# Moving the eviction of the expert output rows from VectorE to ScalarE in the MoE item loops

A Trainium2 kernel in raw Bass, reviewed for correctness before it was run.

## The reference

~~~python
import jax
import jax.numpy as jnp
from jax import lax
import numpy as np
D_MODEL = 1024
BATCH = 1
SEQ = 1024
DEPTH = 2
DEC_BATCH = 8
DEC_SEQ = 8
PAST_LEN = 8192
PAGE_SIZE = 128
N_BRANCH = 4
D_BRANCH = D_MODEL // N_BRANCH
N_GROUPS = 4
GROUP_DIM = D_BRANCH // N_GROUPS
CONV_A_W = 3
CONV_B_W = 31
POOL_WINDOWS = (2, 4, 8, 16)
POOL_MAX = 16
CHUNK = 128
D_PLE = 256
D_FF = 2816
N_EXPERTS = 8
TOP_K = 2
D_FF_EXPERT = 3584
N_DENSE = (DEPTH + 1) // 2
N_MOE = DEPTH // 2
EPS = 1e-6
OFF_A_H = 0
OFF_A_B = OFF_A_H + D_BRANCH
OFF_A_C = OFF_A_B + D_BRANCH
OFF_CF_A = OFF_A_C + D_BRANCH
OFF_CF_B = OFF_CF_A + D_BRANCH
OFF_POOL = OFF_CF_B + D_BRANCH
OFF_U = OFF_POOL + D_BRANCH
OFF_V = OFF_U + D_BRANCH
OFF_GATE = OFF_V + D_BRANCH
IN_COLS = OFF_GATE + N_BRANCH * D_MODEL
kernel_name = 'gated_conv_pool_sgu_hybrid_step'
def _rmsnorm(x, g):
    xf = x.astype(jnp.float32)
    y = xf * lax.rsqrt(jnp.mean(xf * xf, axis=-1, keepdims=True) + EPS)
    return (y * g.astype(jnp.float32)).astype(x.dtype)
def _layernorm(x, g, b):
    xf = x.astype(jnp.float32)
    xc = xf - jnp.mean(xf, axis=-1, keepdims=True)
    var = jnp.mean(xc * xc, axis=-1, keepdims=True)
    y = xc * lax.rsqrt(var + EPS) * g.astype(jnp.float32) + b.astype(jnp.float32)
    return y.astype(x.dtype)
def _cols(z, off):
    return z[..., off:off + D_BRANCH]
def _causal_depthwise_conv(x, buf, w):
    width, ch = w.shape
    xp = jnp.concatenate([buf.astype(x.dtype), x], axis=1)
    y = lax.conv_general_dilated(xp, w.astype(x.dtype)[:, None, :], window_strides=(1,), padding='VALID',
                                 dimension_numbers=('NWC', 'WIO', 'NWC'), feature_group_count=ch)
    return y, xp[:, xp.shape[1] - (width - 1):]
def _multiscale_pool(z, buf, pos0, w_pool, scale):
    n, seq, _ = z.shape
    zp = jnp.concatenate([buf.astype(z.dtype), z], axis=1)
    zf = zp.astype(jnp.float32).reshape(n, seq + POOL_MAX - 1, N_GROUPS, GROUP_DIM)
    cs = jnp.concatenate([jnp.zeros_like(zf[:, :1]), jnp.cumsum(zf, axis=1)], axis=1)
    top = cs[:, POOL_MAX:]
    pos = pos0 + jnp.arange(seq)
    means = []
    for g, w in enumerate(POOL_WINDOWS):
        s = top[:, :, g] - cs[:, POOL_MAX - w:POOL_MAX - w + seq, g]
        cnt = jnp.minimum(w, pos + 1).astype(jnp.float32)[None, :, None]
        means.append(s / cnt)
    pooled = jnp.stack(means, axis=2) - zf[:, POOL_MAX - 1:]
    y = jnp.einsum('blgc,gcd->blgd', pooled.astype(z.dtype), w_pool).reshape(n, seq, D_BRANCH)
    return y * scale, zp[:, zp.shape[1] - (POOL_MAX - 1):]
def _chunk_sgu(u, v, ws, bs):
    n, seq, _ = v.shape
    n_chunks = -(-seq // CHUNK)
    pad = n_chunks * CHUNK - seq
    vp = jnp.pad(v, ((0, 0), (0, pad), (0, 0))).reshape(n, n_chunks, CHUNK, N_GROUPS, GROUP_DIM)
    mask = jnp.tril(jnp.ones((CHUNK, CHUNK), dtype=bool))
    wm = jnp.where(mask, ws, 0).astype(v.dtype)
    s = jnp.einsum('gts,bnsgc->bntgc', wm, vp) + bs.T[:, :, None].astype(v.dtype)
    s = s.reshape(n, n_chunks * CHUNK, D_BRANCH)[:, :seq]
    last = ((seq - 1) // CHUNK) * CHUNK
    return u * s, v[:, last:]
def _swiglu(x, wg, wu, wd):
    h = jax.nn.silu(jnp.einsum('bld,df->blf', x, wg)) * jnp.einsum('bld,df->blf', x, wu)
    return jnp.einsum('blf,fd->bld', h, wd)
def _moe_swiglu(x, w_router, wg, wu, wd):
    shp = x.shape
    xt = x.reshape(-1, D_MODEL)
    logits = jnp.dot(xt.astype(jnp.float32), w_router.astype(jnp.float32))
    top_v, top_i = lax.top_k(logits, TOP_K)
    top_w = jax.nn.softmax(top_v, axis=-1)
    flat_e = top_i.reshape(-1)
    order = jnp.argsort(flat_e)
    tok = order // TOP_K
    xs = xt[tok]
    sizes = jnp.bincount(flat_e, length=N_EXPERTS).astype(jnp.int32)
    h = jax.nn.silu(lax.ragged_dot(xs, wg, sizes)) * lax.ragged_dot(xs, wu, sizes)
    ys = lax.ragged_dot(h, wd, sizes) * top_w.reshape(-1)[order][:, None].astype(x.dtype)
    y = jnp.zeros_like(xt).at[tok].add(ys)
    return y.reshape(shp)
def _trunk(x, p, buf_a, buf_b, buf_pool, pos0, W):
    n, seq, _ = x.shape
    if buf_a is None:
        buf_a = jnp.zeros((DEPTH, n, CONV_A_W - 1, D_BRANCH), x.dtype)
        buf_b = jnp.zeros((DEPTH, n, CONV_B_W - 1, D_BRANCH), x.dtype)
        buf_pool = jnp.zeros((DEPTH, n, POOL_MAX - 1, D_BRANCH), x.dtype)
    new_a, new_b, new_pool, new_v = [], [], [], []
    for i in range(DEPTH):
        xn = _rmsnorm(x, W['norm_mix_g'][i])
        z = jnp.einsum('bld,dk->blk', xn, W['w_in'][i])
        za = _cols(z, OFF_A_C) * _cols(z, OFF_A_H)
        ya, st_a = _causal_depthwise_conv(za, buf_a[i], W['conv_a_w'][i])
        br_a = _cols(z, OFF_A_B) * ya
        glu = _cols(z, OFF_CF_A) * jax.nn.sigmoid(_cols(z, OFF_CF_B))
        yb, st_b = _causal_depthwise_conv(glu, buf_b[i], W['conv_b_w'][i])
        br_b = jax.nn.silu(_layernorm(yb + W['conv_b_bias'][i], W['conv_b_ln_g'][i], W['conv_b_ln_b'][i]))
        br_c, st_p = _multiscale_pool(_cols(z, OFF_POOL), buf_pool[i], pos0, W['pool_w'][i], W['pool_scale'][i])
        v = _layernorm(_cols(z, OFF_V), W['sgu_ln_g'][i], W['sgu_ln_b'][i])
        br_d, st_v = _chunk_sgu(_cols(z, OFF_U), v, W['sgu_w'][i], W['sgu_b'][i])
        branches = jnp.stack([br_a, br_b, br_c, br_d], axis=2)
        proj = jnp.einsum('blic,icd->blid', branches, W['w_branch'][i])
        gates = jax.nn.sigmoid(z[..., OFF_GATE:].reshape(n, seq, N_BRANCH, D_MODEL))
        mixed = jnp.sum(gates * proj, axis=2)
        x = x + jnp.einsum('bld,de->ble', mixed, W['w_out'][i])
        xn = _rmsnorm(x, W['norm_ffn_g'][i])
        j = i // 2
        if i % 2 == 0:
            f = _swiglu(xn, W['ffn_w_gate'][j], W['ffn_w_up'][j], W['ffn_w_down'][j])
        else:
            f = _moe_swiglu(xn, W['router_w'][j], W['moe_w_gate'][j], W['moe_w_up'][j], W['moe_w_down'][j])
        x = x + f
        g = jax.nn.sigmoid(jnp.einsum('bld,de->ble', _rmsnorm(x, W['norm_ple_g'][i]), W['ple_w_gate'][i]))
        x = x + g * jnp.einsum('blp,pd->bld', p[i], W['ple_w_proj'][i])
        new_a.append(st_a)
        new_b.append(st_b)
        new_pool.append(st_p)
        new_v.append(st_v)
    y = _rmsnorm(x, W['final_norm_g'])
    return y, jnp.stack(new_a), jnp.stack(new_b), jnp.stack(new_pool), jnp.stack(new_v)
def setup_inputs(seed: int = 0) -> dict:
    key = jax.random.key(seed)
    ks = iter(jax.random.split(key, 48))
    def nrm(shape, scale=1.0):
        return jax.random.normal(next(ks), shape, jnp.float32) * scale
    def gain(shape):
        return 1.0 + 0.05 * nrm(shape)
    return {
        'x_prompt': nrm((BATCH, SEQ, D_MODEL)),
        'x_sample': nrm((DEC_BATCH, DEC_SEQ, D_MODEL)),
        'state_conv_a': nrm((DEPTH, DEC_BATCH, CONV_A_W - 1, D_BRANCH)),
        'state_conv_b': nrm((DEPTH, DEC_BATCH, CONV_B_W - 1, D_BRANCH)),
        'state_pool': nrm((DEPTH, DEC_BATCH, POOL_MAX - 1, D_BRANCH)),
        'p_prompt': nrm((DEPTH, BATCH, SEQ, D_PLE)),
        'p_sample': nrm((DEPTH, DEC_BATCH, DEC_SEQ, D_PLE)),
        'norm_mix_g': gain((DEPTH, D_MODEL)),
        'w_in': nrm((DEPTH, D_MODEL, IN_COLS), D_MODEL ** -0.5),
        'conv_a_w': nrm((DEPTH, CONV_A_W, D_BRANCH), CONV_A_W ** -0.5),
        'conv_b_w': nrm((DEPTH, CONV_B_W, D_BRANCH), CONV_B_W ** -0.5),
        'conv_b_bias': nrm((DEPTH, D_BRANCH), 0.02),
        'conv_b_ln_g': gain((DEPTH, D_BRANCH)),
        'conv_b_ln_b': nrm((DEPTH, D_BRANCH), 0.02),
        'pool_w': nrm((DEPTH, N_GROUPS, GROUP_DIM, GROUP_DIM), GROUP_DIM ** -0.5),
        'pool_scale': gain((DEPTH, D_BRANCH)),
        'sgu_ln_g': gain((DEPTH, D_BRANCH)),
        'sgu_ln_b': nrm((DEPTH, D_BRANCH), 0.02),
        'sgu_w': nrm((DEPTH, N_GROUPS, CHUNK, CHUNK), CHUNK ** -0.5),
        'sgu_b': gain((DEPTH, N_GROUPS, CHUNK)),
        'w_branch': nrm((DEPTH, N_BRANCH, D_BRANCH, D_MODEL), D_BRANCH ** -0.5),
        'w_out': nrm((DEPTH, D_MODEL, D_MODEL), D_MODEL ** -0.5),
        'norm_ffn_g': gain((DEPTH, D_MODEL)),
        'ffn_w_gate': nrm((N_DENSE, D_MODEL, D_FF), D_MODEL ** -0.5),
        'ffn_w_up': nrm((N_DENSE, D_MODEL, D_FF), D_MODEL ** -0.5),
        'ffn_w_down': nrm((N_DENSE, D_FF, D_MODEL), D_FF ** -0.5),
        'router_w': nrm((N_MOE, D_MODEL, N_EXPERTS), D_MODEL ** -0.5),
        'moe_w_gate': nrm((N_MOE, N_EXPERTS, D_MODEL, D_FF_EXPERT), D_MODEL ** -0.5),
        'moe_w_up': nrm((N_MOE, N_EXPERTS, D_MODEL, D_FF_EXPERT), D_MODEL ** -0.5),
        'moe_w_down': nrm((N_MOE, N_EXPERTS, D_FF_EXPERT, D_MODEL), D_FF_EXPERT ** -0.5),
        'norm_ple_g': gain((DEPTH, D_MODEL)),
        'ple_w_gate': nrm((DEPTH, D_MODEL, D_MODEL), D_MODEL ** -0.5),
        'ple_w_proj': nrm((DEPTH, D_PLE, D_MODEL), D_PLE ** -0.5),
        'final_norm_g': gain((D_MODEL,)),
    }
def reference(x_prompt, x_sample, state_conv_a, state_conv_b, state_pool, p_prompt, p_sample,
              norm_mix_g, w_in, conv_a_w, conv_b_w, conv_b_bias, conv_b_ln_g, conv_b_ln_b,
              pool_w, pool_scale, sgu_ln_g, sgu_ln_b, sgu_w, sgu_b, w_branch, w_out,
              norm_ffn_g, ffn_w_gate, ffn_w_up, ffn_w_down, router_w, moe_w_gate, moe_w_up, moe_w_down,
              norm_ple_g, ple_w_gate, ple_w_proj, final_norm_g):
    W = {
        'norm_mix_g': norm_mix_g, 'w_in': w_in, 'conv_a_w': conv_a_w, 'conv_b_w': conv_b_w,
        'conv_b_bias': conv_b_bias, 'conv_b_ln_g': conv_b_ln_g, 'conv_b_ln_b': conv_b_ln_b,
        'pool_w': pool_w, 'pool_scale': pool_scale, 'sgu_ln_g': sgu_ln_g, 'sgu_ln_b': sgu_ln_b,
        'sgu_w': sgu_w, 'sgu_b': sgu_b, 'w_branch': w_branch, 'w_out': w_out,
        'norm_ffn_g': norm_ffn_g, 'ffn_w_gate': ffn_w_gate, 'ffn_w_up': ffn_w_up, 'ffn_w_down': ffn_w_down,
        'router_w': router_w, 'moe_w_gate': moe_w_gate, 'moe_w_up': moe_w_up, 'moe_w_down': moe_w_down,
        'norm_ple_g': norm_ple_g, 'ple_w_gate': ple_w_gate, 'ple_w_proj': ple_w_proj,
        'final_norm_g': final_norm_g,
    }
    y_prompt, a_p, b_p, pool_p, v_p = _trunk(x_prompt, p_prompt, None, None, None, 0, W)
    y_sample, a_s, b_s, pool_s, v_s = _trunk(x_sample, p_sample, state_conv_a, state_conv_b, state_pool,
                                             PAST_LEN, W)
    return (y_prompt, y_sample, a_p, b_p, pool_p, v_p, a_s, b_s, pool_s, v_s)
_drawn_inputs = setup_inputs
def setup_inputs(seed=0):
    import zlib
    import numpy as np
    out = dict(_drawn_inputs(seed))
    spreads = {}
    factors = {'conv_b_bias': 2.92, 'conv_b_ln_b': 4.911, 'sgu_ln_b': 2.915, 'norm_ple_g': 3.63}
    for name, (base, spread) in spreads.items():
        noise = np.random.default_rng([zlib.crc32(name.encode()), seed]).standard_normal(out[name].shape)
        drawn = base * np.exp(spread * noise) if base else spread * noise
        out[name] = jnp.asarray(drawn.astype(out[name].dtype))
    for name, factor in factors.items():
        out[name] = (out[name] * factor).astype(out[name].dtype)
    return out
~~~

## The kernel before

This version passed the check below.

Parts that the change does not touch are left out, as marked.

~~~python
from contextlib import ExitStack, contextmanager
import concourse.bass as bass
from concourse import mybir
F32 = mybir.dt.float32
F32R = mybir.dt.float32r
I32 = mybir.dt.int32
U32 = mybir.dt.uint32
ALU = mybir.AluOpType
ACT = mybir.ActivationFunctionType
AXX = mybir.AxisListType.X
P = 128
D = 1024
KC = D // P
DEPTH = 2
SEQ = 1024
NSEQ, DSEQ = 8, 8
NTOK = SEQ + NSEQ * DSEQ
NT = -(-NTOK // P)
DB = 256
DFF = 2816
NE = 8
DFE = 3584
EPS = 1e-6
BLOCKS = ((0, 384), (384, 384), (768, 320))
GROUPS = 4
WINDOWS = (2, 4, 8, 16)
POOL_MAX = max(WINDOWS)
OFF_H, OFF_AB, OFF_AC, OFF_CFA, OFF_CFB, OFF_POOL, OFF_U, OFF_V, OFF_GATE = (DB * i for i in range(9))
BR_A, BR_B, BR_C, BR_D = range(4)
CAP = 336
EXTRA = -(-NTOK // CAP) - 1
PAIRS = 2 * NTOK
SLOTS = NE + PAIRS // CAP
FFN_GROUPS = DFF // 256
MOE_GROUPS = DFE // 256
XBLK = ((0, 128), (128, 128), (256, CAP - 256))
SIZES = tuple(range(232, CAP + 1, 8))
LIST = SLOTS + 2
L_EXPERT, L_ROW, L_SIZE, L_NUM = (LIST * i for i in range(4))
RAW, HL, BANKS, LOOK = 2, 4, 6, 3
OUTS = 6
GATHERS = 3
LEAF = 99
# ... lines 44 to 92 left out
def build(nc, A, O):
    es = ExitStack()
    sem = lambda name: es.enter_context(nc.semaphore(name))
# ... lines 96 to 107 left out
    XHI = sb("XHI", [P, KC, NTOK], F32R)
    XLO = sb("XLO", [P, KC, NTOK], F32R)
    WRAW = [sb(f"WRAW{i}", [P, 2048]) for i in range(RAW)]
    WHI_RING = sb("WHI", [P, HL, KC, P], F32R)
    WLO_RING = sb("WLO", [P, HL, KC, P], F32R)
    WHI = [WHI_RING[:, i] for i in range(HL)]
    WLO = [WLO_RING[:, i] for i in range(HL)]
    RSTD = sb("RSTD", [P, NTOK])
    T = [sb(f"T{i}", [P, 384]) for i in range(4)]
    IDF = sb("IDF", [P, P])
    IDR = sb("IDR", [P, P], F32R)
    TRIL = sb("TRIL", [P, P])
    ONES = sb("ONES", [P, P])
    PAR = sb("PAR", [P, 4 * 38 + 7 * KC])
    RTOK = sb("RTOK", [P, NT])
    EPSC = sb("EPSC", [P, 1])
    WIN = sb("WIN", [P, 2])
    WINV = sb("WINV", [P, 2])
    FIXT = sb("FIXT", [P, 2, 16])
    PH = place[0]
    END = nc.sbuf_usable_end
    XHF, XLF = XHI[:].bitcast(F32), XLO[:].bitcast(F32)
    MIXED = at("MIXED", [P, KC, NTOK], F32, PH)
    MLO = at("MLO", [P, KC, NTOK], F32R, PH)
    MHI = at("MHI", [P, KC, NTOK], F32R, PH + 34816)
# ... lines 133 to 144 left out
    V, SWRAW, BDRAW, WT, BD, BIAS, LNG, LNB, ST, PRS, NRS, BNS, MV, VR = sub.values()
    PA, PB, PC = 2, 30, 15
    WA, WB, WC = (p + SEQ + NSEQ * (p + DSEQ) for p in (PA, PB, PC))
    AR1 = PH + 34816
    GLU = at("GLU", [P, 2, WB], F32, AR1)
    SQB = at("SQB", [P, 2, NTOK], F32, AR1)
    up = lambda size: -(-size // 32) * 32
    YB = at("YB", [P, 2, NTOK], F32, AR1 + up(2 * WB * 4))
    AR2 = AR1 + up(2 * WB * 4) + 2 * NTOK * 4
    UB = at("UB", [P, 2, NTOK], F32, AR2)
    ZA = at("ZA", [P, 2, WA], F32, AR2)
    YA = at("YA", [P, 2, NTOK], F32, AR2 + up(2 * WA * 4))
    ZP = at("ZP", [P, 2, WC], F32, AR2)
    YP = at("YP", [P, 2, NTOK], F32, AR2 + up(2 * WC * 4))
    KEEP = at("KEEP", [P, 272], F32, PH + 72896)
    assert AR2 + up(2 * WC * 4) + 2 * NTOK * 4 <= PH + 72896
    XIN = at("XIN", [P, NT, D], F32, PH + 32768)
    SQS = at("SQS", [P, NTOK], F32, PH + 69632)
    PWR = [at(f"PWR{i}", [P, 2, P], F32, PH + 73984 + 1024 * i) for i in range(2)]
    PWL = [at(f"PWL{i}", [P, 2, P], F32R, PH + 73984 + 1024 * i) for i in range(2)]
    PWH = [at(f"PWH{i}", [P, 2, P], F32R, PH + 76032 + 1024 * i) for i in range(2)]
    halves_at = lambda name, low, high: tuple(at(name + x, [P, 2, NTOK], F32R, off) for x, off in (("HI", high), ("LO", low)))
    U_SPLIT = halves_at("U", AR2, AR2 + 2 * NTOK * 4)
    YA_SPLIT = halves_at("YA", AR2 + up(2 * WA * 4), AR2)
    YB_SPLIT = halves_at("YB", AR1 + up(2 * WB * 4), AR1)
    YP_SPLIT = halves_at("YP", AR2 + up(2 * WC * 4), AR2)
    assert AR2 + 4 * NTOK * 4 <= PH + 72896
    OUTST = at("OUTST", [120, DB], F32, PH + 78080)
    PBD = at("PBD", [P, 2, P], F32, PH + 78080 + 1024)
    assert PH + 78080 + 2048 <= END, (PH, END)
    ACC = at("ACC", [P, KC, NTOK], F32, PH)
    HHI = [at(f"HHI{i}", [P, 2, NTOK], F32R, PH + 34816 + 17408 * i) for i in range(2)]
    HLO = [at(f"HLO{i}", [P, 2, NTOK], F32R, PH + 34816 + 17408 * i + 8704) for i in range(2)]
    GS = at("GS", [P, 2, NTOK], F32, PH + 69632)
    XNEW = at("XNEW", [P, KC, NTOK], F32, PH)
    PTOK = at("PTOK", [P, NT, DB], F32, PH + 52224)
    PT = at("PT", [P, 2, NTOK], F32, PH + 34816)
    P_SPLIT = [halves_at("PT", PH + 34816, PH + 43520), halves_at("PTM", PH + 37888, PH + 46592)]
    PTS = [PT, at("PTM", [P, 2, NTOK], F32, PH + 37888)]
    PTILE = [at(f"PTILE{j}", [P, DB], F32, off) for j, off in enumerate(
        [names["RSTD"] + 1024 * i for i in range(4)] + [names["T2"] + 1024 * i for i in range(3)] + [PH + 78080, PH + 79104])]
    YOUT = [at(f"YOUT{i}", [P, D], F32, PH + 34816 + 4096 * i) for i in range(OUTS)]
# ... lines 187 to 194 left out
    XG = mo("XG", [P, 3, D])
    XSH = mo("XSH", [P, KC, CAP], F32R)
    XSL = mo("XSL", [P, KC, CAP], F32R)
    EHI = [mo(f"EHI{i}", [P, 2, CAP], F32R) for i in range(2)]
    ELO = [mo(f"ELO{i}", [P, 2, CAP], F32R) for i in range(2)]
    EG = mo("EG", [P, 2, CAP])
    EACC = mo("EACC", [P, KC, CAP])
    YT = [mo(f"YT{i}", [P, D]) for i in range(2)]
    YT.append(at("YT2", [P, D], F32, PH + 69632))
    LG = mo("LG", [P, NT, NE])
    MX = mo("MX", [P, NT, NE])
    IX = mo("IX", [P, NT, NE], U32)
    IXF = mo("IXF", [P, NT, NE])
    OH = [mo(f"OH{i}", [P, NT, NE]) for i in range(2)]
    SS = mo("SS", [P, NT, NE])
    CS = mo("CS", [P, NT, NE])
    TM = mo("TM", [P, NT, NE])
    POSF = mo("POSF", [P, 2, NT])
    POSI = mo("POSI", [P, 2, NT], I32)
    TW = mo("TW", [P, 2, NT])
    CNT = mo("CNT", [P, NE])
    BASE = at("BASE", [P, NE], F32, PH + 80000)
    ITEMS = mo("ITEMS", [1, 4 * LIST], I32)
    assert o[0] <= PH + 69632, o[0] - PH
    NJ = NE * (EXTRA + 1)
    lo = PH + 73984 + 4096
    XF = [at(f"XF{i}", [P, KC, P], F32, PH + 4096 * i) for i in range(7)]
    LGT = at("LGT", [2 * NE, NTOK], F32, PH + 28672)
    MASK = at("MASK", [P, CAP], F32, lo)
    IDT = at("IDT", [P, NT, 4], I32, PH + 80128)
    LPICK = at("LPICK", [SLOTS, 3, NJ], F32, PH + 33024)
    LSEL = at("LSEL", [SLOTS, NJ], F32, PH + 33408)
    LDIAG = at("LDIAG", [SLOTS, 3, SLOTS], F32, PH + 33536)
    assert 28672 + 4 * NTOK <= 33024 and 12 * SLOTS <= 256 and 4 * NJ <= 128
    IDX = at("IDX", [P, len(XBLK), 4], I32, PH + 80288)
    SCRAP = at("SCRAP", [P, 1], F32, PH + 80352)
    assert PH + 80356 <= END
    o = [PH + 73984]
    RWS = mo("RWS", [P, KC, 2 * NE], F32R)
    RW = mo("RW", [P, KC, NE])
    IOT = mo("IOT", [P, NE])
    RANKS = mo("RANKS", [P, CAP])
    TRIS = mo("TRIS", [P, P])
    TWIN = mo("TWIN", [2 * NE, NE])
    C0 = mo("C0", [P, NT])
    IDS = mo("IDS", [P, len(XBLK)], I32)
    CAPS = mo("CAPS", [P, EXTRA])
    LEVEL = mo("LEVEL", [SLOTS, len(SIZES) - 1])
    SLI = mo("SLI", [SLOTS, 1])
    DESC = mo("DESC", [P, NE])
    FIRST = mo("FIRST", [P, NE])
    KEY = mo("KEY", [P, 4])
    FIRST_EXPERT = mo("FIRST_EXPERT", [1, 1], I32)
    LROW = mo("LROW", [SLOTS, 6, NJ])
    LOUT = mo("LOUT", [SLOTS, 4])
    assert o[0] <= lo
    LCMP = at("LCMP", [SLOTS, NJ, len(SIZES) - 1], F32, lo)
    ROWT = [at(f"ROWT{i}", [P, D], F32, off) for i, off in enumerate(
        [PH + 33792 + 4096 * i for i in range(3)] + [PH + 47232 + 4096 * i for i in range(4)] + [PH + 69632, names["RSTD"]])]
    YG = [[at(f"YG{i}{k}", [P, D], F32, PH + 8192 * i + 4096 * k) for k in range(2)] for i in range(GATHERS)]
    DG = at("DG", [P, 2, NT, P], F32, PH + 24576)
    TC = [at(f"TC{i}", [P, KC, P], F32, off) for i, off in enumerate((PH + 33792, PH + 57984))]
    assert 8192 * GATHERS <= 24576 and NT <= 9
    assert lo + 1920 <= PH + 80000 <= END - 4 * NE
    XR = nc.dram_tensor("token_rows", [NTOK, D], F32).ap()
    XS = nc.dram_tensor("sorted_tokens", [PAIRS + CAP, 4], I32).ap()
    YS = nc.dram_tensor("expert_rows", [PAIRS + CAP, D], F32).ap()
    PS = es.enter_context(nc.psum_tensor("PS", [P, 8, 512], F32))
    S = {n: sem(n) for n in (
        "raw_ready0", "raw_ready1", "folded", "hi_ready", "lo_ready", "pw_ready0", "pw_ready1", "pw_hi", "pw_lo",
        "mm_done", "evicted", "misc_done", "misc_free", "act_req", "act_done", "split_req", "split_hi", "split_done",
        "dve_own", "act_own", "pool_own", "consts", "x_loaded0", "x_loaded1", "x_loaded2", "weighted", "logits_ready", "places_ready", "rtok_ready", "squares_added", "par_loaded", "prs_loaded", "sgu_zeroed", "st_loaded", "sgu_loaded", "pbd_loaded",
        "diag_ready", "sq_ready", "sgu_weights", "v_ready", "br_a", "br_b", "br_c", "br_d", "yb_ready", "lnsq_ready", "pooled",
        "stage_full", "stage_out", *(f"outputs{i}" for i in range(OUTS)), "tok_ready", "p_loaded0", "p_loaded1", "p_ready", "mixed_ready", "rows_ready", "act_scaled", "xf_ready", "idx_ready", "first_known", "rw_split",
        "counts_ready", "items_ready", "scattered", "xg_ready", "xg_used", "xs_ready", "ys_full", "ys_out", *(f"gathered{i}" for i in range(GATHERS)), "gather_used", "combined",
        "xnew_ready", "y_full", "v_out", "par_ready", "rw_loaded", "nrs_loaded", "rtok_clear", "row_squares", "scale_ready", "ids_ready", "mask_ready", "list_ready", "rows_written", "squared", "summed", "sums_taken", "weights_ready", "spacer")}
    mix_l = lambda l: [("col", l)] * 4 + [("col", l)] * 4 + [("col", l)] * 3 + [("col", l)] * 4 + [("col", l)] * 1 + [("col", l)] * 8
    ffn_l = [("col", 2)] * 2 + [("col", 2), ("col", 2), ("row", None)] * (FFN_GROUPS - 1) + [("row", None)]
    kinds = mix_l(0) + [("col", None)] * 4 + ffn_l + [("col", 4)] * 4 + mix_l(1) + [("col", None)] * 4 + [("col", 5)] * 4
    item_kinds = [("col", None)] * 2 + [("col", None), ("col", None), ("row", None)] * (MOE_GROUPS - 1) + [("row", None)]
    T_MOE = 24 + 4 + len(ffn_l) + 4 + 24 + 4
    T_PLE = 24 + 4 + len(ffn_l)
# ... lines 277 to 279 left out
    R_CB, R_CA, R_BIAS, R_LG, R_LB, R_PS = 0, 31, 34, 35, 36, 37
    def raw_view(t, half, kind):
        if kind == "col":
            return WRAW[t][:].rearrange("p (k n) -> p k n", k=KC)[:, :, half * P:(half + 1) * P]
        return WRAW[t][:, half * 1024:(half + 1) * 1024].rearrange("p (k n) -> p k n", k=KC)
# ... lines 285 to 304 left out
    FFN_LOOP, MOE_LOOP = (FFN_GROUPS - 3) // 2, (MOE_GROUPS - 4) // 2
    assert FFN_GROUPS % 2 == 1 and MOE_GROUPS % 2 == 0
    Q_FFN = 3 * KC + 6 + 12 + 48 + 18 + 48 + 6 + 48 + 48 + 24
    Q_LAST_DOWN = Q_FFN + 12 + 36 * (FFN_GROUPS - 1)
    W_FFN = 3 * KC + KC + 3 * KC
    W_LAST_DOWN = W_FFN + 6 * FFN_GROUPS
    W_MIX1 = W_FFN + 6 * FFN_GROUPS + 3 * KC + 3 * KC
    MERGE_EARLY = (AR2 - (PH + 34816)) // (NTOK * 4)
    W_MOE = W_MIX1 + 3 * KC + KC + 3 * KC
    Q_MIX1 = Q_LAST_DOWN + 24 + 48 + 6 + 12 + 48 + 18 + 48 + 6 + 48 + 48
    def ffn_schedule(n, loops):
        steps = list(groups(n))
        return steps[:1], steps[1:5], steps[1 + 4 * loops:]
    def spacer(eng):
        eng.sem_inc(S["spacer"], 1)
    def load_p(q, tiles, l):
# ... lines 321 to 326 left out
    def _(sp):
# ... lines 328 to 350 left out
        for l in range(DEPTH):
# ... lines 352 to 370 left out
            if l == 0:
                wg, wu, wd = (A[n][0] for n in ("ffn_w_gate", "ffn_w_up", "ffn_w_down"))
                wdr = wd.rearrange("(f p) n -> p f n", p=P)
                def step(kind, g, i=0):
                    if kind == "GU":
                        load(cols(wg, i * 512 + g * DB))
# ... lines 377 to 389 left out
            else:
# ... lines 391 to 393 left out
                NF = DFE // P
# ... lines 395 to 399 left out
                tile.n = before
                sp.wait_ge(S["items_ready"], 1)
                extras = sp.value_load(ITEMS[0:1, L_NUM:L_NUM + 1], min_val=0, max_val=SLOTS - NE)
                n_items = extras + NE
                with sp.Fori(0, SLOTS) as it:
                    with sp.If(it < n_items):
                        e = sp.value_load(ITEMS[0:1, bass.ds(it, 1)], min_val=0, max_val=NE - 1)
                        st = looped([tile], it, {tile: len(item_kinds)})
                        def step(kind, g, i=0):
                            if kind == "GU":
                                load(wg[:, bass.ds(e * KC, KC), bass.ds(i * 512 + g * DB, DB)])
# ... lines 411 to 432 left out
    def _(g):
# ... lines 434 to 521 left out
        for c, (r0, n) in enumerate(XBLK):
            g.indirect_dma_start(XG[0:n, c, :], None, XR[0:NTOK, :], bass.IndirectOffsetOnAxis(ap=IDS[0:n, c:c + 1], axis=0)).then_inc(S["xg_ready"], 16)
        g.wait_ge(S["pool_own"], 3)
        for j, (r0, n) in enumerate(XBLK):
            g.dma_start(XS[PAIRS + r0:PAIRS + r0 + n, :], IDT[0:n, j, :]).then_inc(S["scattered"], 16)
        g.wait_ge(S["places_ready"], 1)
        for j in range(NT):
            n = tokens(j)
            for k in range(2):
                g.indirect_dma_start(XS[0:PAIRS, :], bass.IndirectOffsetOnAxis(ap=POSI[0:n, k, j:j + 1], axis=0), IDT[0:n, j, :],
                                     None).then_inc(S["scattered"], 16)
        g.wait_ge(S["scattered"], 16 * (len(XBLK) + 2 * NT))
        g.wait_ge(S["items_ready"], 1)
        extras = g.value_load(ITEMS[0:1, L_NUM:L_NUM + 1], min_val=0, max_val=SLOTS - NE)
        n_items = extras + NE
        load_p(g, PTILE, 1)
        with g.Fori(0, SLOTS) as it:
            with g.If(it < n_items):
                row = g.value_load(ITEMS[0:1, bass.ds(it + L_ROW + 2, 1)], min_val=0, max_val=PAIRS)
                g.wait_ge(S["xg_ready"], it * 48 + 48)
                spacer(g)
                for j, (r0, n) in enumerate(XBLK):
                    g.dma_start(IDX[0:n, j, :], XS[bass.ds(row + r0, n), :]).then_inc(S["idx_ready"], 16)
                g.wait_ge(S["idx_ready"], it * 48 + 48)
                spacer(g)
                g.wait_ge(S["xg_used"], it + 1)
                spacer(g)
                for j, (r0, n) in enumerate(XBLK):
                    g.indirect_dma_start(XG[0:n, j, :], None, XR[0:NTOK, :], bass.IndirectOffsetOnAxis(ap=IDX[0:n, j, 0:1], axis=0)
                                         ).then_inc(S["xg_ready"], 16)
        tile.terms.append((n_items, len(item_kinds)))
        fold(), fold()
        g.wait_ge(S["ys_out"], n_items * 48 + 48)
        spacer(g)
        for j in range(NT):
            n = tokens(j)
            if j >= GATHERS:
                g.wait_ge(S["gather_used"], j - GATHERS + 1)
            for k in range(2):
                g.indirect_dma_start(YG[j % GATHERS][k][0:n, :], None, YS[0:PAIRS, :],
                                     bass.IndirectOffsetOnAxis(ap=POSI[0:n, k, j:j + 1], axis=0)).then_inc(S[f"gathered{j % GATHERS}"], 16)
        for _ in range(2):
            fold()
    @block.tensor
    def _(pe):
# ... lines 567 to 573 left out
        def misc_bank():
            wait(pe, S["misc_free"], m.before(1))
            if m.terms:
                spacer(pe)
# ... lines 578 to 702 left out
        for l in range(DEPTH):
# ... lines 704 to 796 left out
            if l == 0:
                hs = Count()
                def step(kind, g, first=False):
                    if kind == "GU":
                        for u in range(4):
# ... lines 802 to 821 left out
            else:
# ... lines 823 to 865 left out
                for j in range(2, 4):
                    rows(j)
                pe.wait_ge(S["counts_ready"], 1)
                b = misc_bank()
                flat = lambda t: t.rearrange("p j e -> p (j e)")
# ... lines 871 to 884 left out
                pe.addr_align(256, offset=0, max_nops=0)
                pe.wait_ge(S["items_ready"], 1)
                extras = pe.value_load(ITEMS[0:1, L_NUM:L_NUM + 1], min_val=0, max_val=SLOTS - NE)
                hs = Count()
# ... lines 889 to 892 left out
                def prepare(k):
# ... lines 894 to 896 left out
                    ins.then_inc(m.next(), 1)
                def item_out(j):
                    r0, n = XBLK[j]
                    if j == 0:
# ... lines 901 to 943 left out
                with nc.body("pe_further", valid_engines=[pe.engine]):
                    with pe.Fori(0, SLOTS - NE) as it:
                        with pe.If(it < extras):
                            st = looped(cs, it, per)
                            q_item = q.at(q.n)
                            pe.wait_ge(S["xg_ready"], it * 48 + 48)
                            for k in range(KC):
                                prepare(k)
# ... lines 952 to 994 left out
                size = nc.alloc_registers("pe_size", engines=[pe.engine])
                def load_size(place):
                    nc.regs_mov(size, pe.value_load(ITEMS[0:1, bass.ds(place + L_SIZE, 1)], min_val=0, max_val=len(SIZES) - 1))
                load_size(extras)
# ... lines 999 to 1009 left out
                with nc.body("item_first", valid_engines=[pe.engine]):
                    m.n -= KC
                    pe.wait_ge(S["xg_ready"], extras * 48 + 48)
                    spacer(pe)
                    prepare(0)
# ... lines 1015 to 1023 left out
                with nc.body("item_second", valid_engines=[pe.engine]):
# ... lines 1025 to 1044 left out
                    for rows in SIZES:
                        for c, n0 in zip(cs, here):
                            c.n = n0
                        with nc.body(f"item_{rows}", valid_engines=[pe.engine]):
                            def fetch_next(d):
                                if d == 0:
                                    pe.wait_ge(S["xg_ready"], place * 48 + 96)
                                prepare(d)
                            left = {}
# ... lines 1054 to 1082 left out
                for j in range(NT):
                    n = tokens(j)
                    pe.wait_ge(S[f"gathered{j % GATHERS}"], 32 * (j // GATHERS + 1))
                    for h in range(2):
                        b = open_bank()
# ... lines 1088 to 1116 left out
    def _(act):
# ... lines 1118 to 1121 left out
        def convert(misc=False):
# ... lines 1123 to 1126 left out
            if norm is not None and here:
                if half == 0:
# ... lines 1129 to 1131 left out
                    for k in range(KC):
                        act.activation(w[:, k, :], w[:, k, :], ACT.Copy, scale=gain(norm)[:, k:k + 1]).then_inc(scaled.next(), 1)
                    act.wait_ge(scaled.sem, scaled.at(scaled.n))
            elif norm is not None:
# ... lines 1136 to 1140 left out
            if misc:
                act.wait_ge(S["misc_done"], m.at(m.n))
            elif q.n:
                act.wait_ge(S["mm_done"], q.at(q.n))
            act.activation(WHI[halves.n % HL][:], raw_view(tile % RAW, half, kind), ACT.Copy).then_inc(halves.next(), 1)
        def serve(f):
            act.wait_ge(S["act_req"], req.at(req.n + 1))
# ... lines 1148 to 1164 left out
        def split_pw():
            act.wait_ge(S[f"pw_ready{pw.n % 2}"], 16 * (pw.n // 2 + 1))
            act.activation(PWH[pw.n % 2][:], PWR[pw.n % 2][:], ACT.Copy).then_inc(S["pw_hi"], 1)
            pw.n += 1
        pw_loads, pw = Count(), Count()
# ... lines 1170 to 1205 left out
        for t0, n in BLOCKS:
            for c in range(KC):
                act.wait_ge(S["mm_done"], q.n + 1)
                act.activation(XHI[:, c, t0:t0 + n], PS[:, q.n % BANKS, 0:n], ACT.Copy).then_inc(split.next(), 1)
                q.n += 1
        m.n += 2
# ... lines 1212 to 1222 left out
        for l in range(DEPTH):
# ... lines 1224 to 1269 left out
            def merge_high(d):
                act.wait_ge(S["split_req"], split.at(split.n + 1))
                act.activation(MHI[:, d, :], MIXED[:, d, :], ACT.Copy).then_inc(split.next(), 1)
            sigmoid_steps(wb[BR_C], None, after=lambda d: merge_high(d) if d < MERGE_EARLY else None)
            act.wait_ge(S["mm_done"], q.at(q.n))
# ... lines 1275 to 1284 left out
            if l == 0:
                m.n += 3
                def step(kind, g, last=False):
                    if kind == "GU":
                        for f in range(2):
# ... lines 1290 to 1293 left out
                        for f in range(2):
                            convert()
                            q.n += 3
                            for t0, n in BLOCKS:
                                act.wait_ge(S["split_req"], split.at(split.n + 1))
                                act.activation(HHI[g % 2][:, f, t0:t0 + n], T[split.n % 2][:, 0:n], ACT.Copy).then_inc(split.next(), 1)
                    else:
                        convert()
# ... lines 1302 to 1321 left out
            else:
                act.wait_ge(S["scale_ready"], 1)
                for j in range(NT):
                    n = tokens(j)
                    for h in range(2):
                        act.wait_ge(S["mm_done"], q.n + 1)
                        src = PS[0:n, q.n % BANKS, :]
                        act.activation(ROWT[j][0:n, h * 512:h * 512 + 512], src, ACT.Copy, scale=RTOK[0:n, j:j + 1]).then_inc(S["evicted"], 1)
                        q.n += 1
                    act.wait_ge(S["evicted"], q.n)
# ... lines 1332 to 1339 left out
                act.addr_align(256, offset=0, max_nops=0)
                act.wait_ge(S["items_ready"], 1)
                extras = act.value_load(ITEMS[0:1, L_NUM:L_NUM + 1], min_val=0, max_val=SLOTS - NE)
                n_items = extras + NE
                cs = [halves, q, m, req, split]
                per = {halves: 2 * len(item_kinds), q: 12 * MOE_GROUPS, m: 14, req: 2 * MOE_GROUPS, split: KC + 2 * MOE_GROUPS}
                def prepare(k):
                    act.wait_ge(S["misc_done"], m.at(m.n + 1))
                    act.sem_inc(S["spacer"], 1)
                    act.activation(XSH[:, k, :], PS[:, 6 + m.n % 2, 0:CAP], ACT.Copy, scale=gain(3)[:, k:k + 1]).then_inc(split.next(), 1)
                    m.n += 1
                def item_out(number, row):
                    act.wait_ge(S["ys_out"], number * 48)
                    for j, (r0, n) in enumerate(XBLK):
                        act.wait_ge(S["ys_full"], number * 3 + (j + 1))
                        act.dma_start(YS[bass.ds(row + r0, n), :], YT[j][0:n, :]).then_inc(S["ys_out"], 16)
                def step(kind, g, conv, between=lambda: None):
                    if kind == "GU":
                        for f in range(2):
                            conv()
                            q.n += 1
                            serve(lambda: act.activation(EG[:, f, :], EG[:, f, :], ACT.Silu))
                        for f in range(2):
                            conv()
                            q.n += 1
                            act.wait_ge(S["split_req"], split.at(split.n + 1))
                            act.activation(EHI[g % 2][:, f, :], T[split.n % 2][:, 0:CAP], ACT.Copy).then_inc(split.next(), 1)
                    else:
                        conv()
                        between()
                        q.n += KC
                        conv()
                half = lambda h: [prepare(k) for k in range(h * KC // 2, (h + 1) * KC // 2)]
                first, second, *middle, late, last = list(groups(MOE_GROUPS))
                act.br_lt(extras, 1, on_true="act_firsts", on_false="act_further").branch_hint(further)
                with nc.body("act_further", valid_engines=[act.engine]):
                    with act.Fori(0, SLOTS - NE) as it:
                        with act.If(it < extras):
                            row = act.value_load(ITEMS[0:1, bass.ds(it + L_ROW, 1)], min_val=0, max_val=PAIRS)
                            st = looped(cs, it, per)
                            kp[0] = LOOK
                            for k in range(KC):
                                prepare(k)
                            step(*first, convert)
                            step(*second, convert)
                            item_out(it, row)
                            m.n += 6
                            for s in (*middle, late, last):
                                step(*s, convert)
                            leave_items(cs, st, per, extras)
                    act.br("act_firsts")
                nc.switch_bb("act_firsts")
                act.activation(SCRAP[:], EPSC[:], ACT.Copy, scale=gain(3)[:, 0:1])
                for k in range(KC):
                    prepare(k)
                with act.Fori(0, NE) as e:
                    place = extras + e
                    row = act.value_load(ITEMS[0:1, bass.ds(place + L_ROW, 1)], min_val=0, max_val=PAIRS)
                    st = looped(cs, e, per)
                    kp[0] = LOOK
                    def conv():
                        ahead = kp[0] - 2 * len(item_kinds)
                        if ahead >= 0:
                            with act.If(e > NE - 2):
                                act.wait_ge(S["folded"], fold.at(fold.n + 1 + ahead // 2))
                                act.sem_inc(S["spacer"], 1)
                        convert()
                    step(*first, conv)
                    step(*second, conv)
                    item_out(place, row)
                    m.n += 6
                    for s in middle:
                        step(*s, conv)
                    step(*late, conv, between=lambda: half(0))
                    step(*last, conv, between=lambda: half(1))
                leave(cs, st, per, NE)
                row = act.value_load(ITEMS[0:1, bass.ds(n_items + L_ROW, 1)], min_val=0, max_val=PAIRS)
                item_out(n_items, row)
                m.n += 6
                kp[0], kp[1] = kp_main + LOOK, kinds
                fold.n += (LOOK + 1) // 2
                load_pw(A["ple_w_proj"][1], 0)
                split_branch(PTS[1], P_SPLIT[1])
                m.n += 6
                for j in range(NT):
                    n = tokens(j)
                    for h in range(2):
                        act.wait_ge(S["mm_done"], q.at(q.n + 1))
                        act.sem_inc(S["spacer"], 1)
                        src = PS[:, q.n % BANKS, 0:4 * P].rearrange("p (k t) -> p k t", k=4)[:, :, 0:n]
                        act.activation(XHI[:, 4 * h:4 * h + 4, j * P:j * P + n], src, ACT.Copy).then_inc(split.next(), 1)
                        if j > 1 and h == 0:
                            act.wait_ge(S["sums_taken"], j - 1)
# ... lines 1433 to 1441 left out
            for d in range(KC):
# ... lines 1443 to 1449 left out
                def squares(t0, n):
# ... lines 1451 to 1453 left out
                    if l == 1:
                        act.wait_ge(S["split_hi"], split.at(split.n))
                        act.sem_inc(S["spacer"], 1)
                        act.activation(x, x, ACT.Copy, scale=gain(6)[:, d:d + 1]).then_inc(S["xnew_ready"], 1)
                for j, (t0, n) in enumerate(BLOCKS):
                    if j == 2 and d < KC - 1:
# ... lines 1460 to 1464 left out
                    if last:
                        for k in range(KC):
                            act.wait_ge(S["split_req"], split.at(split.n + 1))
                            act.activation(XHI[:, k, t0:t0 + n], XNEW[:, k, t0:t0 + n], ACT.Copy).then_inc(split.next(), 1)
                if d == 0:
                    for t0, n in BLOCKS:
# ... lines 1471 to 1476 left out
        for j in range(NT):
            n = tokens(j)
            if j >= OUTS:
                act.wait_ge(S[f"outputs{j % OUTS}"], 16 * (j // OUTS))
            act.wait_ge(S["misc_done"], m.at(m.n + 1))
            act.sem_inc(S["spacer"], 1)
            act.activation(YOUT[j % OUTS][0:n, 512:D], PS[0:n, 6 + m.n % 2, :], ACT.Copy, scale=RTOK[0:n, j:j + 1]).then_inc(S["misc_free"], 1)
            m.n += 1
            act.wait_ge(S["misc_free"], m.at(m.n))
            act.wait_ge(S["y_full"], j + 1)
            dst = O["y_p"][0, j * P:(j + 1) * P, :] if j < NT - 1 else O["y_s"].rearrange("s t d -> (s t) d")
# ... lines 1488 to 1494 left out
    def _(dve):
# ... lines 1496 to 1500 left out
        def convert():
            kind, norm = kp[1][kp[0] // 2]
            kp[0] += 1
            dve.wait_ge(S["hi_ready"], conv.at(conv.n + 1))
            s = conv.n % HL
            v.do(dve.tensor_tensor(WLO[s][:], raw_view(conv.n // 2 % RAW, conv.n % 2, kind), WHI[s][:].bitcast(F32), ALU.subtract), conv)
        def main_ready():
            dve.wait_ge(S["mm_done"], q.at(q.n + 1))
            return PS[:, q.n % BANKS, :]
        def misc_ready():
            dve.wait_ge(S["misc_done"], m.at(m.n + 1))
            return PS[:, 6 + m.n % 2, :]
        pending = []
# ... lines 1514 to 1712 left out
        for l in range(DEPTH):
# ... lines 1714 to 1954 left out
            if l == 0:
# ... lines 1956 to 1958 left out
                v.sync()
                def step(kind, g, last=False):
                    if kind == "GU":
                        for f in range(2):
# ... lines 1963 to 2014 left out
            else:
# ... lines 2016 to 2115 left out
                EXPERT, ROW, SIZE, ACTIVE, PLACE, OTHER = range(6)
# ... lines 2117 to 2180 left out
                def prepare(k):
                    dve.wait_ge(S["split_hi"], split.at(split.n + 1))
                    spacer(dve)
                    v.do(dve.scalar_tensor_tensor(XSL[:, k, :], PS[:, 6 + m.n % 2, 0:CAP], gain(3)[:, k:k + 1], XSH[:, k, :].bitcast(F32),
                                                  ALU.mult, ALU.subtract), m)
                    v.sync()
                    dve.sem_inc(split.next(), 1)
                    if k == KC - 1:
                        dve.sem_inc(S["split_req"], KC)
                        sreq.n += KC
                        dve.sem_inc(S["xg_used"], 1)
                def item_out(number, j):
                    r0, n = XBLK[j]
                    if j == 0:
                        dve.wait_ge(S["ys_out"], number * 48)
                    for h in range(2):
                        ps = misc_ready()
                        v.do(dve.tensor_copy(YT[j][0:n, h * 512:h * 512 + 512], ps[0:n, :]), m)
                    v.sync()
                    dve.sem_inc(S["ys_full"], 1)
                def step(kind, g, between=lambda d: None):
                    if kind == "GU":
                        for f in range(2):
                            ps = main_ready()
                            v.do(dve.tensor_copy(EG[:, f, :], ps[:, 0:CAP]), q)
                            v.sync()
# ... lines 2207 to 2222 left out
                    else:
# ... lines 2224 to 2234 left out
                        convert()
                first, second, *middle, late, last = list(groups(MOE_GROUPS))
                dve.br_lt(extras, 1, on_true="dve_firsts", on_false="dve_further").branch_hint(further)
                with nc.body("dve_further", valid_engines=[dve.engine]):
                    with dve.Fori(0, SLOTS - NE) as it:
                        with dve.If(it < extras):
                            st = looped(cs, it, per)
                            kp[0] = LOOK
                            for k in range(KC):
                                prepare(k)
                            step(*first)
                            step(*second, between=lambda u: item_out(it, u) if u < len(XBLK) else None)
                            for s in (*middle, late, last):
                                step(*s)
                            leave_items(cs, st, per, extras)
                    dve.br("dve_firsts")
                nc.switch_bb("dve_firsts")
                for k in range(KC):
                    prepare(k)
                with dve.Fori(0, NE) as e:
                    place = extras + e
                    st = looped(cs, e, per)
                    kp[0] = LOOK
                    step(*first)
                    step(*second, between=lambda u: item_out(place, u) if u < len(XBLK) else None)
                    for s in middle:
                        step(*s)
                    step(*late, between=lambda d: prepare(d // 2) if d % 2 else None)
                    step(*last, between=lambda d: None if d % 2 else prepare(KC // 2 + d // 2))
                leave(cs, st, per, NE)
                kp[0], kp[1] = kp_main + LOOK, kinds
                for j in range(len(XBLK)):
                    item_out(n_items, j)
                dve.wait_ge(S["act_done"], req.at(req.n))
                for e in range(2):
                    v.do(dve.tensor_tensor(DG[:, e], IDF[:].unsqueeze(1).to_broadcast([P, NT, P]), TW[:, e, :].unsqueeze(2).to_broadcast([P, NT, P]), ALU.mult))
                v.sync()
                dve.sem_inc(S["weights_ready"], 1)
                p_columns(PTS[1], P_SPLIT[1])
                for j in range(NT):
                    n = tokens(j)
                    for h in range(2):
# ... lines 2277 to 2281 left out
                        dve.sem_inc(split.next(), 1)
                    dve.sem_inc(S["gather_used"], 1)
                    tc = lambda a, b: TC[j % 2][:, a:b, 0:n]
                    v.do(dve.tensor_tensor(tc(0, 4), tc(0, 4), tc(4, 8), ALU.add))
# ... lines 2286 to 2352 left out
_INS = ["x_prompt", "x_sample", "state_conv_a", "state_conv_b", "state_pool", "p_prompt", "p_sample", "norm_mix_g", "w_in",
# ... lines 2354 to 2356 left out
_OUTS = [("y_p", (1, SEQ, D)), ("y_s", (NSEQ, DSEQ, D)),
         ("a_p", (DEPTH, 1, 2, DB)), ("b_p", (DEPTH, 1, 30, DB)), ("c_p", (DEPTH, 1, 15, DB)), ("v_p", (DEPTH, 1, P, DB)),
         ("a_s", (DEPTH, NSEQ, 2, DB)), ("b_s", (DEPTH, NSEQ, 30, DB)), ("c_s", (DEPTH, NSEQ, 15, DB)), ("v_s", (DEPTH, NSEQ, DSEQ, DB))]
def kernel(**inputs):
# ... lines 2361 to 2366 left out
    for name in _INS:
        x = _np.ascontiguousarray(inputs[name])
        arrays[f"in_{name}"] = x
        a[name] = nc.dram_tensor(f"in_{name}", x.shape, _mybir.dt.from_np(x.dtype), kind="ExternalInput").ap()
    for name, shape in _OUTS:
        o[name] = nc.dram_tensor(f"out_{name}", shape, _mybir.dt.float32, kind="ExternalOutput").ap()
# ... lines 2373 to 2376 left out
~~~

## The change

Each expert item's output is transposed into the two misc PSUM banks, copied to `YT` and stored to `YS`. The copies ran on VectorE, which signalled ScalarE through `ys_full` so that ScalarE could issue the stores. The change lets ScalarE copy each block itself between the units of the second gate/up group, free the bank through `misc_free` and issue the store at once. VectorE is relieved of six PSUM copies per item, and the `ys_full` handshake goes away.

~~~diff
--- before.py
+++ after.py
@@ -265,9 +265,9 @@
         "mm_done", "evicted", "misc_done", "misc_free", "act_req", "act_done", "split_req", "split_hi", "split_done",
         "dve_own", "act_own", "pool_own", "consts", "x_loaded0", "x_loaded1", "x_loaded2", "weighted", "logits_ready", "places_ready", "rtok_ready", "squares_added", "par_loaded", "prs_loaded", "sgu_zeroed", "st_loaded", "sgu_loaded", "pbd_loaded",
         "diag_ready", "sq_ready", "sgu_weights", "v_ready", "br_a", "br_b", "br_c", "br_d", "yb_ready", "lnsq_ready", "pooled",
         "stage_full", "stage_out", *(f"outputs{i}" for i in range(OUTS)), "tok_ready", "p_loaded0", "p_loaded1", "p_ready", "mixed_ready", "rows_ready", "act_scaled", "xf_ready", "idx_ready", "first_known", "rw_split",
-        "counts_ready", "items_ready", "scattered", "xg_ready", "xg_used", "xs_ready", "ys_full", "ys_out", *(f"gathered{i}" for i in range(GATHERS)), "gather_used", "combined",
+        "counts_ready", "items_ready", "scattered", "xg_ready", "xg_used", "xs_ready", "ys_out", *(f"gathered{i}" for i in range(GATHERS)), "gather_used", "combined",
         "xnew_ready", "y_full", "v_out", "par_ready", "rw_loaded", "nrs_loaded", "rtok_clear", "row_squares", "scale_ready", "ids_ready", "mask_ready", "list_ready", "rows_written", "squared", "summed", "sums_taken", "weights_ready", "spacer")}
     mix_l = lambda l: [("col", l)] * 4 + [("col", l)] * 4 + [("col", l)] * 3 + [("col", l)] * 4 + [("col", l)] * 1 + [("col", l)] * 8
     ffn_l = [("col", 2)] * 2 + [("col", 2), ("col", 2), ("row", None)] * (FFN_GROUPS - 1) + [("row", None)]
     kinds = mix_l(0) + [("col", None)] * 4 + ffn_l + [("col", 4)] * 4 + mix_l(1) + [("col", None)] * 4 + [("col", 5)] * 4
@@ -1347,24 +1347,33 @@
                     act.wait_ge(S["misc_done"], m.at(m.n + 1))
                     act.sem_inc(S["spacer"], 1)
                     act.activation(XSH[:, k, :], PS[:, 6 + m.n % 2, 0:CAP], ACT.Copy, scale=gain(3)[:, k:k + 1]).then_inc(split.next(), 1)
                     m.n += 1
-                def item_out(number, row):
-                    act.wait_ge(S["ys_out"], number * 48)
-                    for j, (r0, n) in enumerate(XBLK):
-                        act.wait_ge(S["ys_full"], number * 3 + (j + 1))
-                        act.dma_start(YS[bass.ds(row + r0, n), :], YT[j][0:n, :]).then_inc(S["ys_out"], 16)
-                def step(kind, g, conv, between=lambda: None):
+                def item_out(number, row, j):
+                    r0, n = XBLK[j]
+                    if j == 0:
+                        act.wait_ge(S["ys_out"], number * 48)
+                        act.sem_inc(S["spacer"], 1)
+                    for h in range(2):
+                        act.wait_ge(S["misc_done"], m.at(m.n + 1))
+                        act.activation(YT[j][0:n, h * 512:h * 512 + 512], PS[0:n, 6 + m.n % 2, :], ACT.Copy).then_inc(S["misc_free"], 1)
+                        m.n += 1
+                    act.wait_ge(S["misc_free"], m.at(m.n))
+                    act.sem_inc(S["spacer"], 1)
+                    act.dma_start(YS[bass.ds(row + r0, n), :], YT[j][0:n, :]).then_inc(S["ys_out"], 16)
+                def step(kind, g, conv, between=lambda: None, gone=lambda u: None):
                     if kind == "GU":
                         for f in range(2):
                             conv()
                             q.n += 1
                             serve(lambda: act.activation(EG[:, f, :], EG[:, f, :], ACT.Silu))
+                            gone(f)
                         for f in range(2):
                             conv()
                             q.n += 1
                             act.wait_ge(S["split_req"], split.at(split.n + 1))
                             act.activation(EHI[g % 2][:, f, :], T[split.n % 2][:, 0:CAP], ACT.Copy).then_inc(split.next(), 1)
+                            gone(2 + f)
                     else:
                         conv()
                         between()
                         q.n += KC
@@ -1380,11 +1389,9 @@
                             kp[0] = LOOK
                             for k in range(KC):
                                 prepare(k)
                             step(*first, convert)
-                            step(*second, convert)
-                            item_out(it, row)
-                            m.n += 6
+                            step(*second, convert, gone=lambda u: item_out(it, row, u) if u < len(XBLK) else None)
                             for s in (*middle, late, last):
                                 step(*s, convert)
                             leave_items(cs, st, per, extras)
                     act.br("act_firsts")
@@ -1404,19 +1411,17 @@
                                 act.wait_ge(S["folded"], fold.at(fold.n + 1 + ahead // 2))
                                 act.sem_inc(S["spacer"], 1)
                         convert()
                     step(*first, conv)
-                    step(*second, conv)
-                    item_out(place, row)
-                    m.n += 6
+                    step(*second, conv, gone=lambda u: item_out(place, row, u) if u < len(XBLK) else None)
                     for s in middle:
                         step(*s, conv)
                     step(*late, conv, between=lambda: half(0))
                     step(*last, conv, between=lambda: half(1))
                 leave(cs, st, per, NE)
                 row = act.value_load(ITEMS[0:1, bass.ds(n_items + L_ROW, 1)], min_val=0, max_val=PAIRS)
-                item_out(n_items, row)
-                m.n += 6
+                for j in range(len(XBLK)):
+                    item_out(n_items, row, j)
                 kp[0], kp[1] = kp_main + LOOK, kinds
                 fold.n += (LOOK + 1) // 2
                 load_pw(A["ple_w_proj"][1], 0)
                 split_branch(PTS[1], P_SPLIT[1])
@@ -2188,17 +2193,8 @@
                     if k == KC - 1:
                         dve.sem_inc(S["split_req"], KC)
                         sreq.n += KC
                         dve.sem_inc(S["xg_used"], 1)
-                def item_out(number, j):
-                    r0, n = XBLK[j]
-                    if j == 0:
-                        dve.wait_ge(S["ys_out"], number * 48)
-                    for h in range(2):
-                        ps = misc_ready()
-                        v.do(dve.tensor_copy(YT[j][0:n, h * 512:h * 512 + 512], ps[0:n, :]), m)
-                    v.sync()
-                    dve.sem_inc(S["ys_full"], 1)
                 def step(kind, g, between=lambda d: None):
                     if kind == "GU":
                         for f in range(2):
                             ps = main_ready()
@@ -2242,9 +2238,10 @@
                             kp[0] = LOOK
                             for k in range(KC):
                                 prepare(k)
                             step(*first)
-                            step(*second, between=lambda u: item_out(it, u) if u < len(XBLK) else None)
+                            step(*second)
+                            m.n += 2 * len(XBLK)
                             for s in (*middle, late, last):
                                 step(*s)
                             leave_items(cs, st, per, extras)
                     dve.br("dve_firsts")
@@ -2255,17 +2252,17 @@
                     place = extras + e
                     st = looped(cs, e, per)
                     kp[0] = LOOK
                     step(*first)
-                    step(*second, between=lambda u: item_out(place, u) if u < len(XBLK) else None)
+                    step(*second)
+                    m.n += 2 * len(XBLK)
                     for s in middle:
                         step(*s)
                     step(*late, between=lambda d: prepare(d // 2) if d % 2 else None)
                     step(*last, between=lambda d: None if d % 2 else prepare(KC // 2 + d // 2))
                 leave(cs, st, per, NE)
                 kp[0], kp[1] = kp_main + LOOK, kinds
-                for j in range(len(XBLK)):
-                    item_out(n_items, j)
+                m.n += 2 * len(XBLK)
                 dve.wait_ge(S["act_done"], req.at(req.n))
                 for e in range(2):
                     v.do(dve.tensor_tensor(DG[:, e], IDF[:].unsqueeze(1).to_broadcast([P, NT, P]), TW[:, e, :].unsqueeze(2).to_broadcast([P, NT, P]), ALU.mult))
                 v.sync()
~~~

## The check

The check is the build for the chip, then a run in the instruction-level simulator with its race detector on. The run must end, and the outputs must be finite and agree with the reference within bounds. The ways it can end:

A. it passes
B. a data race: two accesses to the same memory (SBUF, PSUM or DRAM) that nothing orders, a PSUM bank conflict among them
C. a semaphore race: a wait that different increments can meet, or an increment or clear that is not ordered with a wait and can change what the wait sees
D. deadlock or hang: instructions wait on each other for ever, whether the build finds the cycle, the simulator stops, or the run times out
E. NaN or inf turns up in an output or on the way
F. wrong values: finite, but they differ from the reference by more than the check allows
G. a read of memory that was never written or still holds another tile's data, or an access out of bounds
H. the build refuses the kernel: no space, an operand or instruction that the hardware rules do not allow, or a check of the builder such as low-precision accumulation
I. the chip stops the program with an error

## The review, before the run

**`misc_free` now has two producers during the MoE phase.** Until this change VectorE was the only producer there, through `v.do(..., m)`; ScalarE joined only for `YOUT` at the end. Now `item_out` increments it from ScalarE, while `prepare` and `p_columns` increment it from VectorE. PE's `misc_bank` waits for `m.before(1)`, a plain count. ScalarE's own wait `act.wait_ge(S["misc_free"], m.at(m.n))` is a count too. Both are sound only if increments arrive in order of bank use, so each hand-over needs an ordering edge.

- `prepare(7)` (VectorE) to `item_out(0)` (ScalarE), inside the loops: `serve` waits for `act_req`. VectorE raises it in the group's steps, after `prepare`'s `v.sync()`. Ordered.
- `prepare(7)` to the closing `item_out(n_items, ...)`: PE must wait for the final `EACC` accumulation, which VectorE does after `prepare(7)`. Ordered, assuming the elided `if j == 0` body holds that wait.
- `item_out(2)` (ScalarE) to `prepare(0)` (VectorE): VectorE waits for `split_hi`. ScalarE raises that only after its own `misc_free` wait. Ordered.
- Closing `item_out(n_items, row, 2)` (ScalarE) to `p_columns(PTS[1], P_SPLIT[1])` (VectorE): no edge is visible.

**The last hand-over in numbers.** Let the last block's halves be misc uses i-1 and i, both freed by ScalarE. The first P transpose is use i+1, and PE needs only `misc_free >= i`, meaning use i-1 is free. VectorE then waits for `misc_done` of i+1, copies and increments.

Nothing makes that increment follow ScalarE's increment for use i. The old code had VectorE free all of these uses itself. The new code has only `m.n += 2 * len(XBLK)` and `dve.wait_ge(S["act_done"], req.at(req.n))`. That wait covers the last Silu request, which ScalarE finished before the closing `item_out`.

Two waits for the value i+1 can therefore be met by either increment. ScalarE's wait before `act.dma_start(YS[...], YT[j]...)` could pass on VectorE's count while `YT[2]` is unfinished. PE's wait before use i+2 could pass while ScalarE still reads bank i%2. In likely timing ScalarE's copy, started right after i-1, finishes first, so values may come out right. A detector that judges ordering should still object. The `m.n += 6` after `split_branch` supports P using six misc banks here.

**`YT` reuse.** `act.wait_ge(S["ys_out"], number * 48)` at j == 0 covers three stores of 16 for every earlier item. Safe.

**`EACC` overwritten by the first down step.** VectorE no longer waits for the transposes. It does wait for `mm_done` of down matmuls that PE should issue after them, and PE completes matmuls in order (the Trainium skill's TensorE page). Safe if PE keeps its transposes in the second group.

**Aliases after the loop.**
- `DG` overlaps `XSL`, whose PE reads precede results VectorE has already consumed.
- The `PTM` buffer overlaps `EHI`/`ELO`/`EG`, covered by `mm_done` and `act_done`.
- `PTMHI` overlaps `EACC`; ScalarE writes it after its own `misc_done` waits.
- `TC[1]` overlaps `YT[0]`, gated by `ys_out` and then `gathered`.

**Counts.** ScalarE's `m` advances 8 + 6 = 14 per item, matching `per`, so bank parity holds. VectorE adds the same six by hand.

**Deadlock.** At `gone(u)` ScalarE has already served unit u and converted `LOOK` = 3 halves ahead. PE can reach the transposes, and ScalarE frees them itself. None found.

**Operands and numerics.** ScalarE may read PSUM and write SBUF. The slices `[0:n, 512]` are unchanged, and `ACT.Copy` in fp32 preserves the value. No new uninitialised read. Every visible use of `ys_full` is removed.

The place that deserves the least trust is the closing `item_out` followed by `p_columns`, on `misc_free`.

A 0.20, B 0.07, C 0.64, D 0.04, E 0.01, F 0.02, G 0.01, H 0.01, I 0.00

Forecast: C

## The result

The version failed with a semaphore race.

~~~text
SemaphoreRace: DVE (I-56032) increments semaphore 112:misc_free from 233 to 234 and is not ordered after Activation (I-45616)'s wait for it >= 233, which can be met by Activation (I-45614) (incremented it to 233) and also by this update: on hardware the wait may pass after either.
~~~

## The repair

A later version passed the same check. Against the failing version:

~~~diff
--- before.py
+++ after.py
@@ -2256,18 +2256,19 @@
                     step(*second)
                     m.n += 2 * len(XBLK)
                     for s in middle:
                         step(*s)
                     step(*late, between=lambda d: prepare(d // 2) if d % 2 else None)
                     step(*last, between=lambda d: None if d % 2 else prepare(KC // 2 + d // 2))
                 leave(cs, st, per, NE)
                 kp[0], kp[1] = kp_main + LOOK, kinds
                 m.n += 2 * len(XBLK)
+                dve.wait_ge(S["misc_free"], m.at(m.n))
                 dve.wait_ge(S["act_done"], req.at(req.n))
                 for e in range(2):
                     v.do(dve.tensor_tensor(DG[:, e], IDF[:].unsqueeze(1).to_broadcast([P, NT, P]), TW[:, e, :].unsqueeze(2).to_broadcast([P, NT, P]), ALU.mult))
                 v.sync()
                 dve.sem_inc(S["weights_ready"], 1)
                 p_columns(PTS[1], P_SPLIT[1])
                 for j in range(NT):
                     n = tokens(j)
                     for h in range(2):
~~~

## Why

**What the lines do.** After `leave(cs, st, per, NE)` both engines' code accounts for six more uses of the misc banks for the closing item.

- ScalarE now frees all six, two per block: `act.activation(YT[j][0:n, ...], PS[0:n, 6 + m.n % 2, :], ACT.Copy).then_inc(S["misc_free"], 1)`. It then runs `act.wait_ge(S["misc_free"], m.at(m.n))` before the block's store.
- VectorE executes nothing for these uses. Its old `item_out` loop became `m.n += 2 * len(XBLK)`, which moves only the Python counter. VectorE's next waits on another engine are `act_done` and whatever `p_columns(PTS[1], P_SPLIT[1])` contains.

**Why nothing orders the two.** `act_done` answers the last Silu request, which ScalarE served before the closing `item_out`. It says nothing about the six copies.

The misc banks are two and alternate, so `misc_bank` on PE waits for `m.before(1)`. A use may start once the use two before it has been freed. PE may therefore fill the next bank while ScalarE still copies the last half of block 2, and VectorE may free that next bank in the meantime.

**The numbers.**

- ScalarE's last two copies bring `misc_free` to 232 and 233.
- PE needs only 232 to begin the following use. VectorE waits for that use's `misc_done`, copies and increments.
- In the simulated run ScalarE's increment came first, so VectorE went from 233 to 234.
- If VectorE had come first it would have gone from 232 to 233. ScalarE's wait for 233 could then have passed on it with the copy into `YT[2]` still running.

That is the message: the wait for 233 "can be met by Activation (I-45614) (incremented it to 233) and also by this update". By the same count, PE's wait before its second use after block 2 could pass early, letting it write the bank ScalarE is reading. The tool does not report that one.

Before the change VectorE freed the closing uses and the `p_columns` uses alike. Its queue order then kept the count and the order of uses in step.

**The repair.** One line, `dve.wait_ge(S["misc_free"], m.at(m.n))`, placed after `m.n += 2 * len(XBLK)`. It makes VectorE wait for the total that includes ScalarE's sixth copy.

VectorE's own earlier increments are already counted, so only ScalarE's can complete that total. From there VectorE cannot add before ScalarE has reached 233, and neither early pass remains possible. This is a cure: it supplies the missing order between the engines and does not merely hide the report.

No other line differs between the failing and the passing version. The hand-overs inside the loops, which the repair leaves alone, were therefore ordered well enough for this check. The reviewed edge there from ScalarE back to VectorE is `split_hi`, raised by the next `prepare` on ScalarE after its own `misc_free` wait.

**Not settled.** No listing ties I-56032 or I-45616 to source lines, and the body of `p_columns` is left out. That I-45616 is the wait after the closing block 2, so that 232 and 233 are ScalarE's last two counts, and that I-56032 is the first bank release in `p_columns`, are inferred from the place of the repair and from 233 being followed by a VectorE increment. No run shows whether any output was wrong.

## On a chip

It could do harm: if VectorE's copy ended before ScalarE's last one, the store to `YS` could read an unfinished `YT[2]`, and PE could later write the bank ScalarE still reads, which the Trainium skill's PSUM page describes as a collision error with wrong data. The code's waits permit this, but ScalarE's copy has a head start, so the bad order looks unlikely; no chip run is shown, and the simulated order was the good one.

## The review in hindsight

The review was right in both letter and place. The deciding step was listing the hand-overs of `misc_free` that the change creates between VectorE and ScalarE and asking for an edge at each. That left "Closing `item_out(n_items, row, 2)` (ScalarE) to `p_columns(PTS[1], P_SPLIT[1])` (VectorE): no edge is visible."

It then checked the one visible wait on another engine in between and saw that `act_done` covers nothing after the last Silu request. It worked out that PE needs only the use before the last to be free. From that followed the tool's finding, that the wait for i+1 can be met by either increment. It also separated likely timing from order, expecting plausible values and an objection from the detector.

No real flaw bears on the result. The in-loop hand-overs it called ordered are borne out by the repaired version, which passes with them unchanged.

## What to carry to other kernels

When work moves from one engine to another, list every semaphore whose increments now come from two engines, and find an ordering edge at each change of producer, loop exits included. Advancing a Python counter such as `m.n += 6` keeps the totals right but orders nothing on the machine. With two alternating banks the producer runs one use ahead, so the next engine's release can stand in for the previous engine's. Here one wait by the incoming engine for the full count closed the gap, because at that point none of its own increments was outstanding and the outgoing engine had to complete the count.
